# A change to a kernel

A Trainium2 kernel in Tile for eight cores. Each change is traced through the code before it is run; then its result is given, and at the end why.

## The inputs

From the reference program:

~~~python
D_MODEL = 1024
BATCH = 1
SEQ = 1024
DEPTH = 1
GDN_HEADS = 4
GDN_HEAD_DIM = 128
GDN_WIDTH = GDN_HEADS * GDN_HEAD_DIM
GDN_CONV = 4
GDN_CHUNK = 64
NSA_Q_HEADS = 8
NSA_KV_HEADS = 2
NSA_HEAD_DIM = 64
NSA_WIDTH = NSA_Q_HEADS * NSA_HEAD_DIM
NSA_KV_WIDTH = NSA_KV_HEADS * NSA_HEAD_DIM
NSA_CMP_LEN = 32
NSA_CMP_STRIDE = 16
NSA_CMP_HIDDEN = 256
NSA_SEL_LEN = 64
NSA_TOPN = 16
NSA_WINDOW = 512
NSA_QBLOCK = 64
NSA_FORCE_SCORE = 1e4
NEG_INF = -1e30
MIX_WIDTH = GDN_WIDTH + NSA_WIDTH
IN_SIZES = (GDN_WIDTH, GDN_WIDTH, GDN_WIDTH, GDN_WIDTH, GDN_HEADS, GDN_HEADS,
            NSA_WIDTH, NSA_KV_WIDTH, NSA_KV_WIDTH, NSA_KV_WIDTH, NSA_KV_WIDTH,
            NSA_KV_WIDTH, NSA_KV_WIDTH, 3 * NSA_Q_HEADS)
IN_WIDTH = 4 * GDN_WIDTH + 2 * GDN_HEADS + NSA_WIDTH + 6 * NSA_KV_WIDTH + 3 * NSA_Q_HEADS
D_FF = 2816
LN_EPS = 1e-5
RMS_EPS = 1e-6
L2_EPS = 1e-6
DN_ALPHA = (2 * DEPTH) ** 0.25
DN_BETA = (8 * DEPTH) ** -0.25
~~~

The reference program's inputs, by name, type and shape, before any split over the cores:

~~~text
x: bfloat16 [1, 1024, 1024]
ln1_g: bfloat16 [1, 1024]
ln1_b: bfloat16 [1, 1024]
ffn1_wg: bfloat16 [1, 1024, 2816]
ffn1_wu: bfloat16 [1, 1024, 2816]
ffn1_wd: bfloat16 [1, 2816, 1024]
w_in: bfloat16 [1, 1024, 3360]
gdn_conv_w: bfloat16 [1, 4, 1536]
gdn_a_log: bfloat16 [1, 4]
gdn_dt_bias: bfloat16 [1, 4]
gdn_norm_w: bfloat16 [1, 128]
nsa_cmp_pos_k: bfloat16 [1, 32, 64]
nsa_cmp_pos_v: bfloat16 [1, 32, 64]
nsa_cmp_k_w1: bfloat16 [1, 2048, 256]
nsa_cmp_k_w2: bfloat16 [1, 256, 64]
nsa_cmp_v_w1: bfloat16 [1, 2048, 256]
nsa_cmp_v_w2: bfloat16 [1, 256, 64]
w_out: bfloat16 [1, 1024, 1024]
ln2_g: bfloat16 [1, 1024]
ln2_b: bfloat16 [1, 1024]
ffn2_wg: bfloat16 [1, 1024, 2816]
ffn2_wu: bfloat16 [1, 1024, 2816]
ffn2_wd: bfloat16 [1, 2816, 1024]
ln3_g: bfloat16 [1, 1024]
ln3_b: bfloat16 [1, 1024]
~~~

## The kernel

This version passes the check below. Parts that the changes do not touch are left out, as marked.

~~~python
import numpy as np
import concourse.bass as bass
from concourse import mybir
from concourse.libnrt import PhysicalAddress, get_dma_mask_from_physical, logical_to_physical_core_id
from concourse.kernels.custom_comms.operand import DstId, remote_transfer
BF = mybir.dt.bfloat16
F32 = mybir.dt.float32
ACT = mybir.ActivationFunctionType
ALU = mybir.AluOpType
AX = mybir.AxisListType
NEG = -1e30
ALPHA = 2.0 ** 0.25
G8 = [list(range(8))]
G2 = [[0, 1], [2, 3], [4, 5], [6, 7]]
def input_shard_spec():
    return {
        "x": (None, ("core_a", "core_b"), None),
        "ffn1_wg": (None, None, "hbm"),
        "ffn1_wu": (None, None, "hbm"),
        "ffn1_wd": (None, "hbm", None),
        "ffn2_wg": (None, None, "hbm"),
        "ffn2_wu": (None, None, "hbm"),
        "ffn2_wd": (None, "hbm", None),
    }
def _consts():
# ... lines 26 to 28 left out
    ident = np.eye(128)
# ... lines 30 to 38 left out
    U = (i[:, None] <= i[None, :]).astype(bf)
# ... lines 40 to 56 left out
def kernel(tc, ins, outs):
# ... lines 58 to 67 left out
    pid_v = nc.vector.partition_id()
    half = pid_sp % 2
    with tc.manual_schedule(engines={mybir.EngineType.SP, mybir.EngineType.PE, mybir.EngineType.DVE, mybir.EngineType.Activation}), tc.sbuf_pool(name="wreg", bufs=1) as wp, tc.sbuf_pool(name="sb", bufs=1) as sb, \
# ... lines 71 to 73 left out
        def place(pool, base, phase, shape, dt, name, bufs=1):
            o = cur.get(phase, base)
            n = int(np.prod(shape[1:])) * mybir.dt.size(dt)
            n = (n + 31) // 32 * 32
            cur[phase] = o + n * bufs
            return lambda: pool.tile(list(shape), dt, name=name, tag=f"{phase}_{name}", offset=o, bufs=bufs)
        def ovt(phase, shape, dt, name):
            return place(ov, 0, f"ov{phase}", shape, dt, name)()
        def bank(name="pb", shape=(128, 512), dt=F32, tag="pb"):
            return pp.tile(list(shape), dt, name=name, tag=tag, bufs=4)
        def nbank(name="pn", shape=(128, 512), dt=F32):
            return bank(name, shape, dt, "pn")
        xo = ovt(1, [128, 2, 1024], BF, "xo")
        nc.sync.dma_start(out=xo[:, 0, :], in_=ins["x"][0, bass.ds(half * 128, 128), :])
        nc.sync.dma_start(out=xo[:, 1, :], in_=ins["x"][0, bass.ds(128 - half * 128, 128), :])
        cb = sb.tile([128, 12 * 128], BF, name="cb")
        nc.scalar.dma_start(out=cb[:, 0:128], in_=cb_d[:, 0:128])
        ident = cb[:, 0:128]
        trim, trimT, wm, wmT = (cb[:, 128 * (1 + k):128 * (2 + k)] for k in range(4))
        def lev(l):
            return cb[:, 128 * (5 + l):128 * (6 + l)]
        FC = [(0, 256), (256, 640), (640, 1024), (1024, 1408)]
        def load_ffn(L, behind=None, between=lambda n: None):
            wg, wu, off = [], [], 0
            for n, (a, b) in enumerate(FC):
                for lst, nm in ((wg, "wg"), (wu, "wu")):
                    t = wp.tile([128, 8, b - a], BF, name=f"{L}{nm}{n}", offset=off)
                    off += 8 * (b - a) * 2
                    dma = nc.sync.dma_start(out=t[:], in_=ins[f"{L}_{nm}"][0, :, a:b].rearrange("(k p) f -> p k f", p=128))
                    if behind is not None and len(wu) == 0 and len(wg) == 0:
                        after(dma, behind)
                    lst.append(t)
                between(n)
            wd = []
            for n, (a, b) in enumerate(((0, 6), (6, 11))):
                t = wp.tile([128, b - a, 1024], BF, name=f"{L}wd{n}", offset=off)
                off += (b - a) * 2048
                nc.sync.dma_start(out=t[:], in_=ins[f"{L}_wd"][0, a * 128:b * 128, :].rearrange("(k p) f -> p k f", p=128))
                wd.append(t)
            return wg, wu, wd
        U = sb.tile([128, 128], BF, name="U")
        mc = sb.tile([128, 64], BF, name="mc")
        mct = sb.tile([64, 128], BF, name="mct")
        cw = place(ov, 22016, "ov_cw", [4, 1536], BF, "cw")()
        lnr = rot.tile([32, 128], BF, name="lnr", bufs=1)
        pos = sb.tile([32, 2, 64], BF, name="pos")
        ga = sb.tile([128, 8], BF, name="ga")
        nw = sb.tile([128, 128], BF, name="nw")
        w2 = sb.tile([128, 2, 2, 64], BF, name="w2c")
        kall = sb.tile([128, 8, 2, 2, 128], BF, name="kall")
        vall = sb.tile([128, 8, 2, 2, 65], BF, name="vall")
        kwin = sb.tile([128, 4, 2, 128], BF, name="kwin")
        for t in (kall[64:128, :, 0], kwin[64:128]):
            nc.gpsimd.memset(t, 0.0)
        def small_loads(n):
# ... lines 129 to 141 left out
            if n == 3:
                dma(out=pos[:, 0, :], in_=ins["nsa_cmp_pos_k"][0, :, :])
                dma(out=pos[:, 1, :], in_=ins["nsa_cmp_pos_v"][0, :, :])
                for kd, s in enumerate("kv"):
                    dma(out=w2[:, kd], in_=ins[f"nsa_cmp_{s}_w2"][0, :, :].rearrange("(t r) d -> r t d", r=128))
                dma(out=kall[64:66, :, 0], in_=krow_d[bass.ds(pid_sp, 1), :, :].rearrange("o r (a c d) -> (o r) a c d", a=8, c=2))
                dma(out=kwin[64:66], in_=wrow_d[bass.ds(pid_sp, 1), :, :].rearrange("o r (a c d) -> (o r) a c d", a=4, c=2))
        W1 = load_ffn("ffn1", between=small_loads)
        R2 = 67584
        off = R2
        CH = [(2056, 3360), (1536, 2056), (512, 1024), (0, 512), (1024, 1536)]
        win = []
        for n, (a, b) in enumerate(CH):
            t = wp.tile([128, 8, b - a], BF, name=f"win{n}", offset=off)
            off += 8 * (b - a) * 2
            win.append(t)
        def load_win(n):
            a, b = CH[n]
            return nc.sync.dma_start(out=win[n][:], in_=ins["w_in"][0, :, a:b].rearrange("(k p) f -> p k f", p=128))
        def wcol(k, a, n):
            for i, (lo, hi) in enumerate(CH):
                if lo <= a and a + n <= hi:
                    return win[i][:, k, a - lo:a - lo + n]
            raise AssertionError
        lnp = {}
        def load_ln(nm):
            for s in ("g", "b"):
                t = sb.tile([128, 1024], BF, name=f"{nm}{s}", tag=f"ln{s}")
                nc.sync.dma_start(out=t[:], in_=ins[f"{nm}_{s}"][0:1, :].partition_broadcast(128))
                lnp[nm, s] = t
        def after(dma, inst):
            tc.add_manual_dep(dma.ins, inst.ins.name, mybir.DependencyInfo(mybir.DependencyClass.Sync, mybir.DependencyReason.DATA), reason="load pacing")
        load_ln("ln1")
        load_win(0)
        load_win(1)
        kown = sb.tile([128, 2, 2, 128], BF, name="kown")
        nc.gpsimd.memset(kown[64:128], 0.0)
        nc.gpsimd.memset(kown[64:66], 1.0)
        nc.gpsimd.memset(kown[64:65], 0.0)
        qT = sb.tile([128, 2, 4, 128], BF, name="qT")
        nc.gpsimd.memset(qT[64:128], 0.0)
        nc.gpsimd.memset(qT[64:65], 1.0)
        kcmp = sb.tile([128, 2, 64], BF, name="kcmp")
# ... lines 185 to 187 left out
        vown = sb.tile([128, 2, 2, 65], BF, name="vown")
        nc.gpsimd.memset(vown[:, :, :, 64:65], 1.0)
        vcmp = sb.tile([64, 2, 65], BF, name="vcmp")
        nc.gpsimd.memset(vcmp[:, :, 64:65], 1.0)
        mhalf = sb.tile([128, 8], F32, name="mhalf")
        nc.gpsimd.memset(mhalf[:], -0.5)
        ones_b = sb.tile([128, 128], BF, name="ones_b")
        nc.gpsimd.memset(ones_b[:], 1.0)
        one_b = sb.tile([128, 1], BF, name="one_b")
        nc.gpsimd.memset(one_b[:], 1.0)
        nm2 = sb.tile([128, 2, 3, 4, 2], BF, name="nm2")
        nc.gpsimd.memset(nm2[:], 1.0)
        def fslice(lst, f):
            for (a, b), t in zip(FC, lst):
                if a <= f * 128 < b:
                    return t, f * 128 - a
        def ffn(W, aT, hT, yo, early, hook=lambda f0: None):
            wg, wu, wd = W
            open_ = {}
            def up(f0, lo, hi):
# ... lines 208 to 215 left out
                if hi == 2:
                    pg, pu = open_.pop(f0)
                    sg = rot.tile([128, 2, 2, 128], BF, name="sg", tag="sg")
# ... lines 219 to 266 left out
        ea = sb.tile([128, 4], F32, name="ea")
        xa = ovt(1, [128, 1024], F32, "xa")
        cwT = sb.tile([128, 48, 1], BF, name="cwT")
        lnT = sb.tile([128, 4, 8], F32, name="lnT")
        dg = [place(wp, 0, "r1_mid", [128, 16, 128], BF, f"dg{i}") for i in range(3)]
        def setup(f0):
            if f0 == 0:
                nc.scalar.activation(ea[:], ga[:, 0:4], ACT.Exp)
            if f0 == 2:
                nc.vector.tensor_scalar(out=xa[:], in0=xo[:, 0, :], scalar1=2.0 * ALPHA, scalar2=None, op0=ALU.mult)
            if f0 == 4:
                pcw = nbank("pcw", (128, 12, 4), BF)
                for c in range(12):
                    nc.tensor.transpose(pcw[:, c, :], cw[:, c * 128:(c + 1) * 128], ident[0:4, 0:4])
                nc.vector.tensor_copy(out=cwT[:, :, 0], in_=pcw[:].rearrange("p a b -> p (a b)"))
                plr = nbank("plr", (128, 32), BF)
                nc.tensor.transpose(plr[:], lnr[:], ident[0:32, 0:32])
                nc.vector.tensor_copy(out=lnT[:].rearrange("p a b -> p (a b)"), in_=plr[:])
            i = {6: 0, 8: 1, 10: 2}.get(f0)
            if i is not None:
                dg[i] = dg[i]()
                nc.vector.tensor_tensor(out=dg[i][:], in0=ident.unsqueeze(1).broadcast_to([128, 16, 128]), in1=cwT[:, 16 * i:16 * i + 16].broadcast_to([128, 16, 128]), op=ALU.mult)
        ym = ffn(W1, lambda k, lo, hi: xT[:, k, lo * 128:hi * 128], hT1, yo, 0, setup)
        p2p(yr[:], lambda me: [(me ^ 1, yo[:], yr[:])])
        eps_of = {"ln1": 4e-5, "ln2": 1e-5, "ln3": 4e-5}
        def norm(y, halves, nm):
            st = rot.tile([128, 2, 6], F32, name="bnst", tag="bnst")
            for n in range(2):
                halves(n)
                nc.vector.bn_stats(out=st[:, n, :], in_=y[:, n * 512:(n + 1) * 512])
            mv = rot.tile([128, 2], F32, name="mv", tag="mv")
            nc.vector.bn_aggr(out=mv[:], in_=st[:])
            rs = rot.tile([128, 2], F32, name="rs", tag="rs")
            nc.vector.tensor_scalar(out=rs[:, 0:1], in0=mv[:, 1:2], scalar1=eps_of[nm], scalar2=None, op0=ALU.add)
            nc.gpsimd.tensor_tensor(out=rs[:, 0:1], in0=rs[:, 0:1], in1=mhalf[:, 0:1], op=ALU.pow)
            nc.vector.scalar_tensor_tensor(out=rs[:, 1:2], in0=mv[:, 0:1], scalar=-1.0, in1=rs[:, 0:1], op0=ALU.mult, op1=ALU.mult)
            xh = rot.tile([128, 1024], BF, name="xh", tag="xh", bufs=1)
            nc.scalar.activation(xh[:, 0:384], y[:, 0:384], ACT.Identity, scale=rs[:, 0:1], bias=rs[:, 1:2])
            nc.vector.tensor_scalar(out=xh[:, 384:1024], in0=y[:, 384:1024], scalar1=mv[:, 0:1], scalar2=rs[:, 0:1], op0=ALU.subtract, op1=ALU.mult)
            return xh
        def affine(xbf, xh, nm):
            nc.vector.tensor_tensor(out=xbf[:], in0=xh[:], in1=lnp[nm, "g"][:], op=ALU.mult)
            nc.vector.tensor_tensor(out=xbf[:], in0=xbf[:], in1=lnp[nm, "b"][:], op=ALU.add)
        def affine_T(dst, xh, i):
            pts = [bank("pt", (128, 4, 128), BF) for _ in range(2)]
            for k in (4, 0, 5, 1, 6, 2, 7, 3):
                nc.tensor.transpose(pts[k // 4][:, k % 4, :], xh[:, k * 128:(k + 1) * 128], ident)
            for k in (4, 0, 5, 1, 6, 2, 7, 3):
                g, b = lnT[:, i, k:k + 1], lnT[:, i + 1, k:k + 1]
                if k < 4:
                    nc.scalar.activation(dst(k), pts[0][:, k, :], ACT.Identity, scale=g, bias=b)
                else:
                    nc.vector.tensor_scalar(out=dst(k), in0=pts[1][:, k - 4, :], scalar1=g, scalar2=b, op0=ALU.mult, op1=ALU.add)
        y1 = ovt(1, [128, 1024], F32, "y1")
        got = nc.vector.tensor_tensor(out=xa[:], in0=xa[:], in1=yr[:], op=ALU.add)
        after(load_win(2), got)
        load_win(3)
        xh = norm(y1, lambda n: nc.vector.tensor_tensor(out=y1[:, n * 512:(n + 1) * 512], in0=ym[n][:], in1=xa[:, n * 512:(n + 1) * 512], op=ALU.add), "ln1")
        hal = ovt(2, [128, 10, 8, 19], BF, "hal")
        nc.vector.memset(hal[:, 0], 0.0)
        nc.vector.memset(hal[:, 9], 0.0)
        kc2 = ovt(2, [128, 2, 3, 144], BF, "kc2")
        x1T = sb.tile([128, 8, 147], BF, name="x1T")
        affine_T(lambda k: x1T[:, k, 3:131], xh, 0)
        hs = sb.tile([128, 8, 19], BF, name="hs")
        nc.vector.tensor_copy(out=hs[:, :, 0:16], in_=x1T[:, :, 3:19])
        nc.vector.tensor_copy(out=hs[:, :, 16:19], in_=x1T[:, :, 128:131])
        def allgather(dsts_srcs):
            with tc.collective(replica_groups=G8, shared_outs=[d for d, _ in dsts_srcs], sems=1) as cc:
                tot = 0
                for d, s in dsts_srcs:
                    tot += cc.remote_dma_broadcast_einops(d, s, remote_sem=cc.sems[0], repeat="R p f -> S p R f")
                cc.wait_inc(cc.sems[0], tot, acquire=[d for d, _ in dsts_srcs])
        allgather([(hal[:, 1:9].rearrange("p r k t -> p r (k t)"), hs[:].rearrange("p k t -> p (k t)"))])
        xown = lambda k: x1T[:, k, 3:131]
# ... lines 342 to 348 left out
        for i, c in enumerate((2952, 3208)):
            for k in range(8):
                nc.tensor.matmul(pv[:, i].rearrange("p a b -> p (a b)"), lhsT=xown(k), rhs=wcol(k, c, 128), start=(k == 0), stop=(k == 7))
        nc.scalar.copy(out=vown[:, :, :, 0:64], in_=pv[:])
        allgather([(kall[0:64].rearrange("p r a b c -> p r (a b c)"), kown[0:64].rearrange("p a b c -> p (a b c)")),
                   (vall[:].rearrange("p r a b c -> p r (a b c)"), vown[:].rearrange("p a b c -> p (a b c)"))])
        pga = bank("pga", (128, 32))
        for i, (c, n) in enumerate(((2048, 8), (3336, 24))):
            for k in range(8):
                nc.tensor.matmul(pga[:, 8 * i:8 * i + n], lhsT=xown(k), rhs=wcol(k, c, n), start=(k == 0), stop=(k == 7))
        pq = nbank("pq", (128, 4, 128))
        for j in range(4):
            for k in range(8):
                nc.tensor.matmul(pq[:, j, :], lhsT=wcol(k, 2056 + j * 128, 128), rhs=xown(k), start=(k == 0), stop=(k == 7))
        tt = sb.tile([128, 32], F32, name="tt")
        nc.vector.tensor_scalar(out=tt[:], in0=pga[:], scalar1=-1.0, scalar2=None, op0=ALU.mult)
        nc.vector.tensor_tensor(out=tt[:, 4:8], in0=pga[:, 4:8], in1=ga[:, 4:8], op=ALU.add)
        sp = sb.tile([128, 32], F32, name="sp")
        nc.scalar.activation(sp[:], tt[:], ACT.Softplus)
        qv = qT[0:64].rearrange("p v (j h) t -> p (v j) h t", h=2)
        nc.scalar.mul(out=qv[:, :, 0, :], in_=pq[0:64], mul=0.125)
        g = sb.tile([128, 4], F32, name="g")
        nc.vector.scalar_tensor_tensor(out=g[:], in0=sp[:, 4:8], scalar=-1.0, in1=ea[:], op0=ALU.mult, op1=ALU.mult)
        def split3(x, n, name):
            t = sb.tile([128, 3, n], BF, name=name)
            r = sb.tile([128, n], F32, name=name + "r")
            nc.vector.tensor_copy(out=t[:, 0], in_=x)
            for i in (1, 2):
                nc.vector.tensor_tensor(out=r[:], in0=(x if i == 1 else r[:]), in1=t[:, i - 1], op=ALU.subtract)
                nc.vector.tensor_copy(out=t[:, i], in_=r[:])
            return t
        g3 = split3(g[:], 4, "g3")
        ar = sb.tile([128, 5, 4], F32, name="ar")
        nc.vector.tensor_scalar(out=ar[:, 0], in0=sp[:, 0:4], scalar1=-1.0, scalar2=None, op0=ALU.mult)
        def cumulate():
            pgc = bank("pgc", (128, 2, 4))
            for r, w in enumerate((U, ones_b)):
                for i in range(3):
                    nc.tensor.matmul(pgc[:, r, :], lhsT=w[:], rhs=g3[:, i], start=(i == 0), stop=(i == 2))
            nc.vector.tensor_copy(out=ar[:, 3:5], in_=pgc[:])
            nc.vector.tensor_tensor(out=ar[:, 1], in0=ar[:, 0], in1=ar[:, 3], op=ALU.add)
            nc.vector.tensor_tensor(out=ar[:, 2], in0=ar[:, 4], in1=ar[:, 3], op=ALU.subtract)
            nc.vector.tensor_scalar(out=ngc[:], in0=ar[:, 3], scalar1=-1.0, scalar2=None, op0=ALU.mult)
            v8 = sb.tile([128, 2, 4], F32, name="v8")
            nc.vector.tensor_copy(out=v8[:, 0], in_=ar[:, 1])
            nc.vector.tensor_copy(out=v8[:, 1], in_=ar[:, 3])
            return split3(v8[:].rearrange("p a b -> p (a b)"), 8, "v3")
        ngc = sb.tile([128, 4], F32, name="ngc")
        zs = sb.tile([128, 4, 128], BF, name="zs")
        def project_z():
            pz = bank("pz")
            for k in range(8):
                nc.tensor.matmul(pz[:], lhsT=xown(k), rhs=wcol(k, 1536, 512), start=(k == 0), stop=(k == 7))
            nc.scalar.activation(zs[:].rearrange("p h d -> p (h d)"), pz[:], ACT.Silu)
            nc.vector.tensor_tensor(out=zs[:], in0=zs[:], in1=nw[:].unsqueeze(1).broadcast_to([128, 4, 128]), op=ALU.mult)
        mid = lambda shape, dt, name, bufs=1: place(wp, 0, "r1_mid", shape, dt, name, bufs=bufs)
        t3 = lambda shape, dt, name: place(ov, 8192, "ov3", shape, dt, name)()
        w1 = mid([128, 2, 16, 256], BF, "w1c")()
        cv = mid([128, 12, 128], BF, "cv")()
        raw = ovt(2, [128, 12, 131], BF, "raw")
        nc.vector.tensor_scalar(out=qv[:, :, 1, :], in0=pq[64:128], scalar1=0.125, scalar2=None, op0=ALU.mult)
        got = nc.vector.tensor_copy(out=x1T[:, :, 0:3], in_=hal[:, bass.ds(pid_v, 1), :, 16:19].rearrange("p o k t -> p (o k) t"))
        nc.vector.tensor_copy(out=x1T[:, :, 131:147], in_=hal[:, bass.ds(pid_v + 2, 1), :, 0:16].rearrange("p o k t -> p (o k) t"))
        after(load_win(4), got)
        def project(i):
            for c0, m in ((4 * i, 3), (4 * i + 3, 1)):
                pr = bank("pr", (128, 3, 131))
                for j in range(m):
                    for k in range(8):
                        nc.tensor.matmul(pr[:, j, :], lhsT=wcol(k, (c0 + j) * 128, 128), rhs=x1T[:, k, 0:131], start=(k == 0), stop=(k == 7))
                if m == 3:
                    nc.vector.tensor_copy(out=raw[:, c0:c0 + m, :], in_=pr[:, 0:m])
                else:
                    nc.scalar.copy(out=raw[:, c0:c0 + m, :], in_=pr[:, 0:m])
        def conv(i):
            pcv = bank("pcv", (128, 4, 128))
            for j in range(4):
                for t in range(4):
                    nc.tensor.matmul(pcv[:, j, :], lhsT=dg[i][:, 4 * j + t, :], rhs=raw[:, 4 * i + j, t:t + 128], start=(t == 0), stop=(t == 3))
            nc.scalar.activation(cv[:, 4 * i:4 * i + 4, :], pcv[:], ACT.Silu)
        sq = t3([128, 2, 4, 128], BF, "sq")
        rn = sb.tile([128, 2, 4], F32, name="rn")
        def norms(i, src):
            nc.vector.tensor_tensor(out=sq[:, i], in0=src, in1=src, op=ALU.mult)
            pss = bank("pss", (128, 4))
            for h in range(4):
                nc.tensor.matmul(pss[:, h:h + 1], lhsT=sq[:, i, h, :], rhs=one_b[:], start=True, stop=True)
            nc.vector.tensor_scalar(out=rn[:, i], in0=pss[:], scalar1=1e-6, scalar2=None, op0=ALU.add)
            nc.gpsimd.tensor_tensor(out=rn[:, i], in0=rn[:, i], in1=mhalf[:, 0:4], op=ALU.pow)
        HP = (slice(0, 2), slice(2, 4))
        ib = ident.unsqueeze(1).broadcast_to([128, 4, 128])
        cp = (lambda out, in_: nc.vector.tensor_copy(out=out, in_=in_), lambda out, in_: nc.scalar.copy(out=out, in_=in_))
        PT = sb.tile([128, 4, 128], BF, name="PT")
        Us = sb.tile([128, 4, 128], BF, name="Us")
        nW = sb.tile([128, 4, 128], BF, name="nW")
        QS = sb.tile([128, 4, 128], BF, name="QS")
        So = sb.tile([128, 4, 128], BF, name="So")
        ogd = sb.tile([128, 4, 128], BF, name="ogd")
        gte = sb.tile([128, 24], F32, name="gte")
        gate = gte[:].rearrange("p (v g b) -> p b v g", v=2, b=3)
        keep = {}
        vwin = sb.tile([128, 4, 2, 65], BF, name="vwin")
        def window():
            for s in range(4):
                keep["win"] = nc.vector.tensor_copy(out=kwin[0:64, s], in_=kall[0:64, bass.ds((pid_v + (4 + s)) % 8, 1), 1].rearrange("p o c d -> p (o c) d"))
                nc.vector.tensor_copy(out=vwin[:, s], in_=vall[:, bass.ds((pid_v + (4 + s)) % 8, 1), 1].rearrange("p o c d -> p (o c) d"))
            for kd, s in enumerate("kv"):
                dma = nc.sync.dma_start(out=w1[:, kd], in_=ins[f"nsa_cmp_{s}_w1"][0, :, :].rearrange("(p r) h -> r p h", r=128))
                if kd == 0:
                    after(dma, keep["win"])
        def gdn():
            qcT, kcT = cv[:, 0:4], cv[:, 4:8]
            project(1)
            v3 = cumulate()
            project(0)
            conv(1)
            norms(1, kcT)
            E = [t3([128, 4, 128], BF, n) for n in ("EL", "EP")]
            EL, EP = E
            pE = [bank("pel", (128, 4, 128)) for _ in range(2)]
            for a in range(2):
                for h in range(4):
                    for i in range(3):
                        nc.tensor.matmul(pE[a][:, h, :], lhsT=v3[:, i, 4 * a + h:4 * a + h + 1].broadcast_to([128, 128]), rhs=ident, start=(i == 0), stop=False)
                    nc.tensor.matmul(pE[a][:, h, :], lhsT=ident, rhs=trimT, start=False, stop=True)
            conv(0)
            project(2)
            window()
            rkb = sb.tile([128, 4], BF, name="rkb")
            nc.vector.tensor_copy(out=rkb[:], in_=rn[:, 1])
            pbc = bank("pbc", (128, 4, 128))
            for h in range(4):
                nc.tensor.matmul(pbc[:, h, :], lhsT=rkb[:, h:h + 1].broadcast_to([128, 128]), rhs=ident, start=True, stop=True)
            knT = t3([128, 4, 128], BF, "knT")
            nc.vector.tensor_tensor(out=knT[:], in0=kcT, in1=pbc[:], op=ALU.mult)
            conv(2)
            pkk = bank("pkk", (128, 4, 128))
            for h in range(4):
                nc.tensor.matmul(pkk[:, h, :], lhsT=knT[:, h, :], rhs=knT[:, h, :], start=True, stop=True)
            project_z()
            for a in range(2):
                for h in range(4):
                    nc.scalar.activation(E[a][:, h, :], pE[a][:, h, :], ACT.Exp, bias=ngc[:, h:h + 1])
            sc = sb.tile([128, 5, 4, 1], F32, name="sc")
            nc.scalar.activation(sc[:].rearrange("p a b o -> p (a b o)"), ar[:].rearrange("p a b -> p (a b)"), ACT.Exp)
            nc.scalar.activation(gte[:], sp[:, 8:32], ACT.Exp, scale=-1.0)
            norms(0, qcT)
            LT = t3([128, 4, 128], BF, "LT")
            nc.vector.tensor_tensor(out=LT[:], in0=pkk[:], in1=EL[:], op=ALU.mult)
            nB = []
            for l in range(7):
                t = t3([128, 4, 128], BF, f"nB{l}")
                eng = nc.vector if l < 3 else nc.gpsimd
                eng.tensor_tensor(out=t[:], in0=LT[:], in1=lev(l).unsqueeze(1).broadcast_to([128, 4, 128]), op=ALU.mult)
                if l == 0:
# ... lines 504 to 506 left out
            XT = [nB[0][:, HP[a]] for a in range(2)]
            X = []
            for a in range(2):
                px = bank("px", (128, 2, 128), BF)
                for h in range(2):
                    nc.tensor.transpose(px[:, h, :], XT[a][:, h, :], ident)
                x = mk["X"][a]()
                cp[a](x[:], px[:])
                X.append(x)
            for i in (1, 2):
                nc.vector.tensor_tensor(out=sc[:, i, :, 0], in0=sc[:, i, :, 0], in1=rn[:, 1], op=ALU.mult)
            yield 1
            rhsT = mid([128, 4, 256], BF, "rhsT")()
            kd_ = mid([128, 4, 128], BF, "kd")()
            qe = mid([128, 4, 128], BF, "qe")()
            glI = mid([128, 4, 128], BF, "glI")()
            b4 = lambda i: sc[:, i].broadcast_to([128, 4, 128])
            def side(l):
                if l == 2:
                    pm = nbank("pm", (128, 4, 128))
                    for h in range(4):
                        nc.tensor.matmul(pm[:, h, :], lhsT=knT[:, h, :], rhs=qcT[:, h, :], start=True, stop=True)
                    nc.vector.tensor_tensor(out=PT[:], in0=pm[:], in1=EP[:], op=ALU.mult)
                if l in (3, 4, 5):
                    c0 = {3: 8, 4: 4, 5: 0}[l]
                    pn = nbank("pn", (128, 4, 128), BF)
                    for h in range(4):
                        nc.tensor.transpose(pn[:, h, :], cv[:, c0 + h, :], ident)
                    if l == 3:
                        nc.vector.tensor_tensor(out=rhsT[:, :, 0:128], in0=pn[:], in1=b4(0), op=ALU.mult)
                        nc.vector.tensor_tensor(out=glI[:], in0=ib, in1=b4(4), op=ALU.mult)
                    elif l == 4:
                        nc.vector.tensor_tensor(out=rhsT[:, :, 128:256], in0=pn[:], in1=b4(1), op=ALU.mult)
                        nc.vector.tensor_tensor(out=kd_[:], in0=pn[:], in1=b4(2), op=ALU.mult)
                    else:
                        nc.vector.tensor_tensor(out=qe[:], in0=pn[:], in1=b4(3), op=ALU.mult)
            for l in range(1, 7):
                Z = []
                for a in range(2):
                    pz_ = bank("pZ", (128, 2, 128))
                    nc.tensor.matmul(pz_[:], lhsT=ident, rhs=ib[:, 0:2], start=True, stop=True)
                    for h in range(2):
                        nc.tensor.matmul(pz_[:, h, :], lhsT=nB[l][:, 2 * a + h, :], rhs=X[a][:, h, :], start=False, stop=True, skip_group_check=True)
                    z = mk["Z"][a]()
                    cp[1](z[:], pz_[:])
                    Z.append(z)
                side(l)
                yield 1
                nX, nXT = [], []
                for a in range(2):
                    if l < 6:
                        pxx = bank("pxx", (128, 2, 128))
                        for h in range(2):
                            nc.tensor.matmul(pxx[:, h, :], lhsT=XT[a][:, h, :], rhs=Z[a][:, h, :], start=True, stop=True)
                        x = mk["X"][a]()
                        cp[1](x[:], pxx[:])
                        nX.append(x)
                    pxt = bank("pxt", (128, 2, 128))
                    for h in range(2):
                        nc.tensor.matmul(pxt[:, h, :], lhsT=Z[a][:, h, :], rhs=XT[a][:, h, :], start=True, stop=True)
                    xt = mk["XT"][a]()
                    cp[1 if l < 6 else a](xt[:], pxt[:])
                    nXT.append(xt)
                X, XT = nX, nXT
                yield 1
            MB = [mid([128, 2, 2, 128], BF, f"MB{a}")() for a in range(2)]
            mball = [place(wp, R2 + 29184, "r2_m", [128, 8, 2, 2, 128], BF, f"mball{a}")() for a in range(2)]
            for a in range(2):
                puw = bank("puw", (128, 2, 2, 128))
                for h in range(2):
                    nc.tensor.matmul(puw[:, h].rearrange("p a b -> p (a b)"), lhsT=XT[a][:, h, :], rhs=rhsT[:, 2 * a + h, :], start=True, stop=True)
                nc.scalar.mul(out=nW[:, HP[a]], in_=puw[:, :, 1], mul=-1.0)
                nc.vector.tensor_copy(out=Us[:, HP[a]], in_=puw[:, :, 0])
# ... lines 580 to 619 left out
            rq = sb.tile([128, 4], F32, name="rq")
            nc.vector.tensor_scalar(out=rq[:], in0=rn[:, 0], scalar1=float(128.0 ** -0.5), scalar2=None, op0=ALU.mult)
            osq = rot.tile([128, 4, 128], BF, name="osq", tag="osq", bufs=1)
            oss = sb.tile([128, 4], F32, name="oss")
# ... lines 624 to 626 left out
            orr = sb.tile([128, 4, 1], F32, name="orr")
# ... lines 628 to 632 left out
        onsa = sb.tile([128, 8, 64], BF, name="onsa")
        def branch_tiles(br, kv):
            if br == 1:
                return [(kown[:, 0, kv, :], vown[:, 0, kv, :], trim, trimT, 128)] + \
                       [(kall[:, j, 0, kv, :], vall[:, j, 0, kv, :], None, None, 128) for j in range(7)]
            if br == 2:
                return [(kown[:, 1, kv, :], vown[:, 1, kv, :], trim, trimT, 128)] + \
                       [(kwin[:, s, kv, :], vwin[:, s, kv, :], wm if s == 0 else None, wmT if s == 0 else None, 128) for s in range(4)]
            return [(kcmp[:, kv, :], vcmp[:, kv, :], mc[:], mct[:], 64)]
        mx = sb.tile([128, 2, 4, 2, 8], F32, name="mx")
        mm = sb.tile([128, 2, 3, 4], F32, name="mm")
        x1 = sb.tile([128, 1024], BF, name="x1", tag="x1")
# ... lines 645 to 659 left out
        def maxima_cmp(kv):
            pS = nbank("pSc", (128, 4, 64))
            for gq in range(4):
                nc.tensor.matmul(pS[:, gq, :], lhsT=qT[:, kv, gq, :], rhs=kcmp[:, kv, :], start=True, stop=False)
                nc.tensor.matmul(pS[:, gq, :], lhsT=ident, rhs=mc[:], start=False, stop=True)
            nc.vector.tensor_reduce(out=mm[:, kv, 0], in_=pS[:], axis=AX.X, op=ALU.max)
            nc.vector.tensor_scalar(out=nm2[:, kv, 0, :, 1], in0=mm[:, kv, 0], scalar1=-1e29, scalar2=-1.0, op0=ALU.max, op1=ALU.mult)
        mkpe = place(wp, R2 + 16384, "r2_pe", [128, 4, 128], BF, "pe", bufs=4)
        obs = {}
        def prep(br, kv):
            pr_ = nbank("pmr", (128, 4, 128))
            for gq in range(4):
                nc.tensor.matmul(pr_[64:66, gq, :], lhsT=nm2[:, kv, br, gq, :], rhs=ident, start=True, stop=True)
            qa = rot.tile([128, 4, 128], BF, name="qa", tag="qa")
            nc.vector.tensor_copy(out=qa[:], in_=qT[:, kv])
            nc.scalar.copy(out=qa[64:66], in_=pr_[64:66])
            return qa
        def finish(br, kv, po):
            cf = rot.tile([128, 4, 1], F32, name="cf", tag="cf")
            nc.vector.tensor_scalar(out=cf[:, :, 0], in0=po[:, :, 64], scalar1=1e-30, scalar2=None, op0=ALU.max)
            nc.vector.reciprocal(out=cf[:], in_=cf[:])
            nc.vector.tensor_tensor(out=cf[:, :, 0], in0=cf[:, :, 0], in1=gate[:, br, kv], op=ALU.mult)
            ob = rot.tile([128, 4, 64], F32, name="ob", tag="ob", bufs=3)
            nc.vector.tensor_tensor(out=ob[:], in0=po[:, :, 0:64], in1=cf[:].broadcast_to([128, 4, 64]), op=ALU.mult)
            if kv in obs:
                last = len(obs[kv][1]) == 2
                dst = onsa[:, 4 * kv:4 * kv + 4, :] if last else ob[:]
                nc.vector.tensor_tensor(out=dst, in0=obs[kv][0][:], in1=ob[:], op=ALU.add)
            obs[kv] = (ob, obs.get(kv, (None, []))[1] + [br])
        def attend(order):
            steps = [(o, i) for o in order for i in range(len(branch_tiles(*o)))]
            D = 2
# ... lines 692 to 718 left out
        def nsa():
# ... lines 720 to 725 left out
            for kd in range(2):
                nc.tensor.transpose(ppos[:, kd, :], pos[:, kd, :], ident[0:32, 0:32])
            for kd in range(2):
                for par in range(2):
                    nc.vector.tensor_copy(out=kc2[par * 64:(par + 1) * 64, kd, 2, 0:32].rearrange("p (a b) -> p a b", b=2)[:, :, 0], in_=ppos[:, kd, :].rearrange("p (a b) -> p a b", b=2)[:, :, par])
            for kv in range(2):
                nc.vector.tensor_copy(out=kc2[0:64, :, kv, :], in_=pc[kv * 64:(kv + 1) * 64, :, :])
                nc.scalar.copy(out=kc2[64:128, :, kv, 0:143], in_=pc[kv * 64:(kv + 1) * 64, :, 1:144])
            wo = place(wp, R2, "r2_wo", [128, 8, 1024], BF, "wo")()
            keep["wo"] = wo
            nc.sync.dma_start(out=wo[:], in_=ins["w_out"][0, :, :].rearrange("(k p) f -> p k f", p=128))
            yield
            m0 = maxima(0, 2)
            for _ in range(4):
# ... lines 740 to 751 left out
            pcol = sb.tile([128, 4, 1], F32, name="pcol")
            nc.vector.tensor_copy(out=pcol[:], in_=ph[:, :, 16:17])
            hx = sb.tile([128, 4, 16], F32, name="hx")
            nc.vector.tensor_tensor(out=hx[:], in0=ph[:, :, 0:16], in1=pcol[:].broadcast_to([128, 4, 16]), op=ALU.add)
            h2 = sb.tile([128, 4, 16], F32, name="h2")
# ... lines 757 to 760 left out
            h3 = sb.tile([128, 4, 16], F32, name="h3")
# ... lines 762 to 765 left out
            hg = sb.tile([128, 4, 16], BF, name="hg")
# ... lines 767 to 771 left out
            cown = sb.tile([64, 2, 16], BF, name="cown")
            nc.vector.tensor_copy(out=cown[:], in_=pcm[:])
            call = sb.tile([64, 8, 2, 2, 8], BF, name="call")
# ... lines 775 to 786 left out
            vcT = sb.tile([64, 2, 64], BF, name="vcT")
# ... lines 788 to 797 left out
        other = nsa()
# ... lines 799 to 801 left out
        for _ in other:
# ... lines 803 to 806 left out
        mixT = sb.tile([128, 8, 128], BF, name="mixT", tag="mixT")
# ... lines 808 to 812 left out
        nc.scalar.copy(out=mixT[:, 4:8], in_=pmx[:, 4:8])
        nc.vector.tensor_copy(out=mixT[:, 0:4], in_=pmx[:, 0:4])
        y2 = ovt(4, [128, 1024], F32, "y2")
        pw = [nbank("pwo") for _ in range(2)]
        for n in range(2):
            for i, k in enumerate((4, 5, 6, 7, 0, 1, 2, 3)):
                nc.tensor.matmul(pw[n][:], lhsT=mixT[:, k, :], rhs=wo[:, k, n * 512:(n + 1) * 512], start=(i == 0), stop=(i == 7))
        xh2 = norm(y2, lambda n: nc.vector.scalar_tensor_tensor(out=y2[:, n * 512:(n + 1) * 512], in0=x1[:, n * 512:(n + 1) * 512], scalar=ALPHA, in1=pw[n][:], op0=ALU.mult, op1=ALU.add), "ln2")
        x2T = ovt(4, [128, 2, 8, 128], BF, "x2T")
        affine_T(lambda k: x2T[:, 0, k, :], xh2, 2)
        p2p(x2T[:, 1], lambda me: [(me ^ 1, x2T[:, 0], x2T[:, 1])])
        x2 = sb.tile([128, 8, 128], BF, name="x2", tag="mixT").rearrange("p a b -> p (a b)")
        affine(x2, xh2, "ln2")
        load_ln("ln3")
        hT2 = ovt(4, [128, 11, 256], BF, "hT2")
        yo2 = ovt(4, [128, 1024], BF, "yo2")
# ... lines 829 to 836 left out
        x3 = sb.tile([128, 1024], BF, name="x3", tag="x1")
# ... lines 838 to 842 left out
~~~

## The check

Each version is built for the chip and then run in the instruction-level simulator with its race detector on. The run must end, and the outputs must be finite and agree with the reference within bounds. A version can fail by a data race, a semaphore race, a deadlock, NaN or inf, wrong values, a read of memory that it has not written, or a refusal by the build. The simulator fills memory that was never written with NaN and refuses most reads of bytes that still belong to an earlier tile. Tile gives a tile its slot at its first write; tiles of one tag take their slots in the order in which the code first writes them, while other ready work may be reordered; a deadlock over slots is found when the kernel is built. The race detector takes semaphore waits and drains, with what follows from them, as order. Queue order serves between TensorE's matmuls and transposes, except in the row-tile case below; on another engine it does not order a compute instruction's write after an earlier compute instruction's read, whatever the distance. It also counts as data races, when nothing orders them, two engines on one PSUM bank and 32-partition quadrant, reads included; two matmuls from different row tiles of one tiling mode into one bank and quadrant; and two Pool instructions in which different Q7 cores both read or both write the same 16 partitions, the cores being counted from each operand's start partition. A wait on an engine's compute instruction covers its earlier compute instructions. Most reads of SBUF or PSUM bytes last written under another tensor's name are refused, padding included.

## Change 1, to the kernel above

~~~diff
--- before.py
+++ after.py
@@ -149,7 +149,7 @@
         W1 = load_ffn("ffn1", between=small_loads)
         R2 = 67584
         off = R2
-        CH = [(2056, 3360), (1536, 2056), (512, 1024), (0, 512), (1024, 1536)]
+        CH = [(2056, 2824), (2824, 3360), (1536, 2056), (512, 1024), (0, 512), (1024, 1536)]
         win = []
         for n, (a, b) in enumerate(CH):
             t = wp.tile([128, 8, b - a], BF, name=f"win{n}", offset=off)
@@ -171,8 +171,6 @@
                 lnp[nm, s] = t
         def after(dma, inst):
             tc.add_manual_dep(dma.ins, inst.ins.name, mybir.DependencyInfo(mybir.DependencyClass.Sync, mybir.DependencyReason.DATA), reason="load pacing")
-        load_ln("ln1")
-        load_win(0)
         load_win(1)
         kown = sb.tile([128, 2, 2, 128], BF, name="kown")
         nc.gpsimd.memset(kown[64:128], 0.0)
@@ -278,7 +276,7 @@
                 pcw = nbank("pcw", (128, 12, 4), BF)
                 for c in range(12):
                     nc.tensor.transpose(pcw[:, c, :], cw[:, c * 128:(c + 1) * 128], ident[0:4, 0:4])
-                nc.vector.tensor_copy(out=cwT[:, :, 0], in_=pcw[:].rearrange("p a b -> p (a b)"))
+                nc.vector.tensor_scalar(out=cwT[:, :, 0], in0=pcw[:].rearrange("p a b -> p (a b)"), scalar1=0.5, scalar2=None, op0=ALU.mult)
                 plr = nbank("plr", (128, 32), BF)
                 nc.tensor.transpose(plr[:], lnr[:], ident[0:32, 0:32])
                 nc.vector.tensor_copy(out=lnT[:].rearrange("p a b -> p (a b)"), in_=plr[:])
@@ -319,8 +317,9 @@
                     nc.vector.tensor_scalar(out=dst(k), in0=pts[1][:, k - 4, :], scalar1=g, scalar2=b, op0=ALU.mult, op1=ALU.add)
         y1 = ovt(1, [128, 1024], F32, "y1")
         got = nc.vector.tensor_tensor(out=xa[:], in0=xa[:], in1=yr[:], op=ALU.add)
-        after(load_win(2), got)
-        load_win(3)
+        after(load_win(3), got)
+        load_win(0)
+        load_win(4)
         xh = norm(y1, lambda n: nc.vector.tensor_tensor(out=y1[:, n * 512:(n + 1) * 512], in0=ym[n][:], in1=xa[:, n * 512:(n + 1) * 512], op=ALU.add), "ln1")
         hal = ovt(2, [128, 10, 8, 19], BF, "hal")
         nc.vector.memset(hal[:, 0], 0.0)
@@ -356,17 +355,34 @@
         for i, (c, n) in enumerate(((2048, 8), (3336, 24))):
             for k in range(8):
                 nc.tensor.matmul(pga[:, 8 * i:8 * i + n], lhsT=xown(k), rhs=wcol(k, c, n), start=(k == 0), stop=(k == 7))
-        pq = nbank("pq", (128, 4, 128))
-        for j in range(4):
-            for k in range(8):
-                nc.tensor.matmul(pq[:, j, :], lhsT=wcol(k, 2056 + j * 128, 128), rhs=xown(k), start=(k == 0), stop=(k == 7))
+        raw = ovt(2, [128, 12, 131], BF, "raw")
+        got = nc.vector.tensor_copy(out=x1T[:, :, 0:3], in_=hal[:, bass.ds(pid_v, 1), :, 16:19].rearrange("p o k t -> p (o k) t"))
+        nc.vector.tensor_copy(out=x1T[:, :, 131:147], in_=hal[:, bass.ds(pid_v + 2, 1), :, 0:16].rearrange("p o k t -> p (o k) t"))
+        after(load_win(5), got)
+        load_win(2)
+        def project(i):
+            for c0, m in ((4 * i, 3), (4 * i + 3, 1)):
+                pr = bank("pr", (128, 3, 131))
+                for j in range(m):
+                    for k in range(8):
+                        nc.tensor.matmul(pr[:, j, :], lhsT=wcol(k, (c0 + j) * 128, 128), rhs=x1T[:, k, 0:131], start=(k == 0), stop=(k == 7))
+                if m == 3:
+                    nc.vector.tensor_copy(out=raw[:, c0:c0 + m, :], in_=pr[:, 0:m])
+                else:
+                    nc.scalar.copy(out=raw[:, c0:c0 + m, :], in_=pr[:, 0:m])
         tt = sb.tile([128, 32], F32, name="tt")
         nc.vector.tensor_scalar(out=tt[:], in0=pga[:], scalar1=-1.0, scalar2=None, op0=ALU.mult)
         nc.vector.tensor_tensor(out=tt[:, 4:8], in0=pga[:, 4:8], in1=ga[:, 4:8], op=ALU.add)
         sp = sb.tile([128, 32], F32, name="sp")
         nc.scalar.activation(sp[:], tt[:], ACT.Softplus)
-        qv = qT[0:64].rearrange("p v (j h) t -> p (v j) h t", h=2)
-        nc.scalar.mul(out=qv[:, :, 0, :], in_=pq[0:64], mul=0.125)
+        tiny = sb.tile([128, 1], F32, name="tiny")
+        table = lambda f: nc.scalar.activation(tiny[:], mhalf[:, 0:1], f)
+        table(ACT.Tanh)
+        project(1)
+        pq = nbank("pq", (128, 4, 128))
+        for j in range(4):
+            for k in range(8):
+                nc.tensor.matmul(pq[:, j, :], lhsT=wcol(k, 2056 + j * 128, 128), rhs=xown(k), start=(k == 0), stop=(k == 7))
         g = sb.tile([128, 4], F32, name="g")
         nc.vector.scalar_tensor_tensor(out=g[:], in0=sp[:, 4:8], scalar=-1.0, in1=ea[:], op0=ALU.mult, op1=ALU.mult)
         def split3(x, n, name):
@@ -380,52 +396,43 @@
         g3 = split3(g[:], 4, "g3")
         ar = sb.tile([128, 5, 4], F32, name="ar")
         nc.vector.tensor_scalar(out=ar[:, 0], in0=sp[:, 0:4], scalar1=-1.0, scalar2=None, op0=ALU.mult)
-        def cumulate():
-            pgc = bank("pgc", (128, 2, 4))
-            for r, w in enumerate((U, ones_b)):
-                for i in range(3):
-                    nc.tensor.matmul(pgc[:, r, :], lhsT=w[:], rhs=g3[:, i], start=(i == 0), stop=(i == 2))
-            nc.vector.tensor_copy(out=ar[:, 3:5], in_=pgc[:])
-            nc.vector.tensor_tensor(out=ar[:, 1], in0=ar[:, 0], in1=ar[:, 3], op=ALU.add)
-            nc.vector.tensor_tensor(out=ar[:, 2], in0=ar[:, 4], in1=ar[:, 3], op=ALU.subtract)
-            nc.vector.tensor_scalar(out=ngc[:], in0=ar[:, 3], scalar1=-1.0, scalar2=None, op0=ALU.mult)
-            v8 = sb.tile([128, 2, 4], F32, name="v8")
-            nc.vector.tensor_copy(out=v8[:, 0], in_=ar[:, 1])
-            nc.vector.tensor_copy(out=v8[:, 1], in_=ar[:, 3])
-            return split3(v8[:].rearrange("p a b -> p (a b)"), 8, "v3")
         ngc = sb.tile([128, 4], F32, name="ngc")
+        pgc = bank("pgc", (128, 2, 4))
+        for r, w in enumerate((U, ones_b)):
+            for i in range(3):
+                nc.tensor.matmul(pgc[:, r, :], lhsT=w[:], rhs=g3[:, i], start=(i == 0), stop=(i == 2))
+        nc.vector.tensor_copy(out=ar[:, 2:4], in_=pgc[:])
+        nc.vector.tensor_tensor(out=ar[:, 1], in0=ar[:, 0], in1=ar[:, 2], op=ALU.add)
+        nc.vector.tensor_scalar(out=ngc[:], in0=ar[:, 2], scalar1=-1.0, scalar2=None, op0=ALU.mult)
+        v3 = split3(ar[:, 1:3].rearrange("p a b -> p (a b)"), 8, "v3")
+        nc.vector.tensor_tensor(out=ar[:, 4], in0=ar[:, 3], in1=ar[:, 2], op=ALU.subtract)
+        qv = qT[0:64].rearrange("p v (j h) t -> p (v j) h t", h=2)
+        for h in range(2):
+            nc.scalar.mul(out=qv[:, :, h, :], in_=pq[h * 64:(h + 1) * 64], mul=0.125)
         zs = sb.tile([128, 4, 128], BF, name="zs")
+        def silu2(out, u):
+            th = rot.tile([128, 512], F32, name="th", tag="th", bufs=1)
+            nc.scalar.activation(th[:], u, ACT.Tanh)
+            nc.vector.scalar_tensor_tensor(out=out, in0=th[:], scalar=1.0, in1=u, op0=ALU.add, op1=ALU.mult)
         def project_z():
-            pz = bank("pz")
+            pz = nbank("pz")
             for k in range(8):
                 nc.tensor.matmul(pz[:], lhsT=xown(k), rhs=wcol(k, 1536, 512), start=(k == 0), stop=(k == 7))
-            nc.scalar.activation(zs[:].rearrange("p h d -> p (h d)"), pz[:], ACT.Silu)
-            nc.vector.tensor_tensor(out=zs[:], in0=zs[:], in1=nw[:].unsqueeze(1).broadcast_to([128, 4, 128]), op=ALU.mult)
+            th = rot.tile([128, 512], F32, name="thz", tag="th", bufs=1)
+            nc.scalar.activation(th[:], pz[:], ACT.Tanh, scale=0.5)
+            fz = zs[:].rearrange("p h d -> p (h d)")
+            nc.vector.scalar_tensor_tensor(out=fz, in0=th[:], scalar=1.0, in1=pz[:], op0=ALU.add, op1=ALU.mult)
+            nc.vector.scalar_tensor_tensor(out=zs[:], in0=zs[:], scalar=0.5, in1=nw[:].unsqueeze(1).broadcast_to([128, 4, 128]), op0=ALU.mult, op1=ALU.mult)
         mid = lambda shape, dt, name, bufs=1: place(wp, 0, "r1_mid", shape, dt, name, bufs=bufs)
         t3 = lambda shape, dt, name: place(ov, 8192, "ov3", shape, dt, name)()
         w1 = mid([128, 2, 16, 256], BF, "w1c")()
         cv = mid([128, 12, 128], BF, "cv")()
-        raw = ovt(2, [128, 12, 131], BF, "raw")
-        nc.vector.tensor_scalar(out=qv[:, :, 1, :], in0=pq[64:128], scalar1=0.125, scalar2=None, op0=ALU.mult)
-        got = nc.vector.tensor_copy(out=x1T[:, :, 0:3], in_=hal[:, bass.ds(pid_v, 1), :, 16:19].rearrange("p o k t -> p (o k) t"))
-        nc.vector.tensor_copy(out=x1T[:, :, 131:147], in_=hal[:, bass.ds(pid_v + 2, 1), :, 0:16].rearrange("p o k t -> p (o k) t"))
-        after(load_win(4), got)
-        def project(i):
-            for c0, m in ((4 * i, 3), (4 * i + 3, 1)):
-                pr = bank("pr", (128, 3, 131))
-                for j in range(m):
-                    for k in range(8):
-                        nc.tensor.matmul(pr[:, j, :], lhsT=wcol(k, (c0 + j) * 128, 128), rhs=x1T[:, k, 0:131], start=(k == 0), stop=(k == 7))
-                if m == 3:
-                    nc.vector.tensor_copy(out=raw[:, c0:c0 + m, :], in_=pr[:, 0:m])
-                else:
-                    nc.scalar.copy(out=raw[:, c0:c0 + m, :], in_=pr[:, 0:m])
         def conv(i):
             pcv = bank("pcv", (128, 4, 128))
             for j in range(4):
                 for t in range(4):
                     nc.tensor.matmul(pcv[:, j, :], lhsT=dg[i][:, 4 * j + t, :], rhs=raw[:, 4 * i + j, t:t + 128], start=(t == 0), stop=(t == 3))
-            nc.scalar.activation(cv[:, 4 * i:4 * i + 4, :], pcv[:], ACT.Silu)
+            silu2(cv[:, 4 * i:4 * i + 4, :].rearrange("p a b -> p (a b)"), pcv[:].rearrange("p a b -> p (a b)"))
         sq = t3([128, 2, 4, 128], BF, "sq")
         rn = sb.tile([128, 2, 4], F32, name="rn")
         def norms(i, src):
@@ -454,45 +461,37 @@
                 nc.vector.tensor_copy(out=vwin[:, s], in_=vall[:, bass.ds((pid_v + (4 + s)) % 8, 1), 1].rearrange("p o c d -> p (o c) d"))
             for kd, s in enumerate("kv"):
                 dma = nc.sync.dma_start(out=w1[:, kd], in_=ins[f"nsa_cmp_{s}_w1"][0, :, :].rearrange("(p r) h -> r p h", r=128))
-                if kd == 0:
-                    after(dma, keep["win"])
         def gdn():
             qcT, kcT = cv[:, 0:4], cv[:, 4:8]
-            project(1)
-            v3 = cumulate()
+            conv(1)
             project(0)
-            conv(1)
             norms(1, kcT)
+            rkb = sb.tile([128, 4], BF, name="rkb")
+            nc.vector.tensor_copy(out=rkb[:], in_=rn[:, 1])
             E = [t3([128, 4, 128], BF, n) for n in ("EL", "EP")]
             EL, EP = E
-            pE = [bank("pel", (128, 4, 128)) for _ in range(2)]
-            for a in range(2):
+            def decay(a):
+                pE = bank("pE", (128, 4, 128))
                 for h in range(4):
                     for i in range(3):
-                        nc.tensor.matmul(pE[a][:, h, :], lhsT=v3[:, i, 4 * a + h:4 * a + h + 1].broadcast_to([128, 128]), rhs=ident, start=(i == 0), stop=False)
-                    nc.tensor.matmul(pE[a][:, h, :], lhsT=ident, rhs=trimT, start=False, stop=True)
-            conv(0)
-            project(2)
-            window()
-            rkb = sb.tile([128, 4], BF, name="rkb")
-            nc.vector.tensor_copy(out=rkb[:], in_=rn[:, 1])
+                        nc.tensor.matmul(pE[:, h, :], lhsT=v3[:, i, 4 * a + h:4 * a + h + 1].broadcast_to([128, 128]), rhs=ident, start=(i == 0), stop=False)
+                    nc.tensor.matmul(pE[:, h, :], lhsT=ident, rhs=trimT, start=False, stop=True)
+                for h in range(4):
+                    nc.scalar.activation(E[a][:, h, :], pE[:, h, :], ACT.Exp, bias=ngc[:, h:h + 1])
+            decay(0)
             pbc = bank("pbc", (128, 4, 128))
             for h in range(4):
                 nc.tensor.matmul(pbc[:, h, :], lhsT=rkb[:, h:h + 1].broadcast_to([128, 128]), rhs=ident, start=True, stop=True)
             knT = t3([128, 4, 128], BF, "knT")
             nc.vector.tensor_tensor(out=knT[:], in0=kcT, in1=pbc[:], op=ALU.mult)
-            conv(2)
+            conv(0)
             pkk = bank("pkk", (128, 4, 128))
             for h in range(4):
                 nc.tensor.matmul(pkk[:, h, :], lhsT=knT[:, h, :], rhs=knT[:, h, :], start=True, stop=True)
-            project_z()
-            for a in range(2):
-                for h in range(4):
-                    nc.scalar.activation(E[a][:, h, :], pE[a][:, h, :], ACT.Exp, bias=ngc[:, h:h + 1])
+            project(2)
             sc = sb.tile([128, 5, 4, 1], F32, name="sc")
             nc.scalar.activation(sc[:].rearrange("p a b o -> p (a b o)"), ar[:].rearrange("p a b -> p (a b)"), ACT.Exp)
             nc.scalar.activation(gte[:], sp[:, 8:32], ACT.Exp, scale=-1.0)
-            norms(0, qcT)
             LT = t3([128, 4, 128], BF, "LT")
             nc.vector.tensor_tensor(out=LT[:], in0=pkk[:], in1=EL[:], op=ALU.mult)
             nB = []
@@ -513,8 +512,9 @@
                 x = mk["X"][a]()
                 cp[a](x[:], px[:])
                 X.append(x)
-            for i in (1, 2):
+            for i in (1, 4):
                 nc.vector.tensor_tensor(out=sc[:, i, :, 0], in0=sc[:, i, :, 0], in1=rn[:, 1], op=ALU.mult)
+            window()
             yield 1
             rhsT = mid([128, 4, 256], BF, "rhsT")()
             kd_ = mid([128, 4, 128], BF, "kd")()
@@ -522,7 +522,12 @@
             glI = mid([128, 4, 128], BF, "glI")()
             b4 = lambda i: sc[:, i].broadcast_to([128, 4, 128])
             def side(l):
+                if l == 1:
+                    conv(2)
+                    decay(1)
+                    norms(0, qcT)
                 if l == 2:
+                    project_z()
                     pm = nbank("pm", (128, 4, 128))
                     for h in range(4):
                         nc.tensor.matmul(pm[:, h, :], lhsT=knT[:, h, :], rhs=qcT[:, h, :], start=True, stop=True)
@@ -534,12 +539,12 @@
                         nc.tensor.transpose(pn[:, h, :], cv[:, c0 + h, :], ident)
                     if l == 3:
                         nc.vector.tensor_tensor(out=rhsT[:, :, 0:128], in0=pn[:], in1=b4(0), op=ALU.mult)
-                        nc.vector.tensor_tensor(out=glI[:], in0=ib, in1=b4(4), op=ALU.mult)
+                        nc.vector.tensor_tensor(out=glI[:], in0=ib, in1=b4(3), op=ALU.mult)
                     elif l == 4:
                         nc.vector.tensor_tensor(out=rhsT[:, :, 128:256], in0=pn[:], in1=b4(1), op=ALU.mult)
-                        nc.vector.tensor_tensor(out=kd_[:], in0=pn[:], in1=b4(2), op=ALU.mult)
+                        nc.vector.tensor_tensor(out=kd_[:], in0=pn[:], in1=b4(4), op=ALU.mult)
                     else:
-                        nc.vector.tensor_tensor(out=qe[:], in0=pn[:], in1=b4(3), op=ALU.mult)
+                        nc.vector.tensor_tensor(out=qe[:], in0=pn[:], in1=b4(2), op=ALU.mult)
             for l in range(1, 7):
                 Z = []
                 for a in range(2):
@@ -550,8 +555,6 @@
                     z = mk["Z"][a]()
                     cp[1](z[:], pz_[:])
                     Z.append(z)
-                side(l)
-                yield 1
                 nX, nXT = [], []
                 for a in range(2):
                     if l < 6:
@@ -568,7 +571,8 @@
                     cp[1 if l < 6 else a](xt[:], pxt[:])
                     nXT.append(xt)
                 X, XT = nX, nXT
-                yield 1
+                side(l)
+                yield 2
             MB = [mid([128, 2, 2, 128], BF, f"MB{a}")() for a in range(2)]
             mball = [place(wp, R2 + 29184, "r2_m", [128, 8, 2, 2, 128], BF, f"mball{a}")() for a in range(2)]
             for a in range(2):
@@ -731,6 +735,7 @@
             for kv in range(2):
                 nc.vector.tensor_copy(out=kc2[0:64, :, kv, :], in_=pc[kv * 64:(kv + 1) * 64, :, :])
                 nc.scalar.copy(out=kc2[64:128, :, kv, 0:143], in_=pc[kv * 64:(kv + 1) * 64, :, 1:144])
+            load_ln("ln1")
             wo = place(wp, R2, "r2_wo", [128, 8, 1024], BF, "wo")()
             keep["wo"] = wo
             nc.sync.dma_start(out=wo[:], in_=ins["w_out"][0, :, :].rearrange("(k p) f -> p k f", p=128))
@@ -817,6 +822,7 @@
         for n in range(2):
             for i, k in enumerate((4, 5, 6, 7, 0, 1, 2, 3)):
                 nc.tensor.matmul(pw[n][:], lhsT=mixT[:, k, :], rhs=wo[:, k, n * 512:(n + 1) * 512], start=(i == 0), stop=(i == 7))
+        table(ACT.Silu)
         xh2 = norm(y2, lambda n: nc.vector.scalar_tensor_tensor(out=y2[:, n * 512:(n + 1) * 512], in0=x1[:, n * 512:(n + 1) * 512], scalar=ALPHA, in1=pw[n][:], op0=ALU.mult, op1=ALU.add), "ln2")
         x2T = ovt(4, [128, 2, 8, 128], BF, "x2T")
         affine_T(lambda k: x2T[:, 0, k, :], xh2, 2)
~~~

### Trace

1. The diff, hunk by hunk.
 - `CH`: six chunks replace five; the `win` tiles and `wcol` indices change.
 - `load_ln("ln1")` and `load_win(0)` leave the early loads; `load_win(1)` stays.
 - `cwT`: the copy becomes a multiply by 0.5.
 - After `got` on `xa`: `load_win(3)`, `load_win(0)`, `load_win(4)`.
 - After `pga`: `raw`, the halo copies, `load_win(5)`, `load_win(2)`, `project`, `tiny`, `table`, `project(1)`, then `pq`.
 - `cumulate` is inlined; `ar` rows are reordered; both `qv` halves go to ScalarE; `silu2`, the tag `th` and a new `project_z` on tag `pn` appear.
 - `window` drops a pacing dependency and moves; `gdn` is reordered with `decay`.
 - `sc` indices 2, 3, 4 are permuted; `side` gains work; yields change.
 - `load_ln("ln1")` enters `nsa`; `table(ACT.Silu)` comes before `norm` of `y2`.

2. Layout of `win`. The widths are 768, 536, 520, 512, 512, 512, at 16 bytes a column. Offsets from R2: win0 0 to 12288, win1 to 20864, win2 to 29184, win3 to 37376, win4 to 45568, win5 to 53760. The old total was (1304+520+3·512)·16 = 53760, so the region does not grow. `wo` (16384 bytes at R2) covers win0 and part of win1. `mball` at R2+29184 starts exactly at win3. `r2_pe` ends at R2+20480, inside win1. No printed tile of R2 covers win2, so a later `project_z` is not overwritten by one of these.

3. Does every `wcol` call find a chunk that holds its columns?
 - `(2952,128)` and `(3208,128)` lie in (2824, 3360), win1.
 - `(3336,24)` ends at 3360, win1.
 - `(2056+j*128,128)` ends at 2568, win0.
 - `(1536,512)` ends at 2048, win2.
 - `(2048,8)` ends at 2056, win2, columns 512 to 519.
 - `project(i)` reads 0 to 1535, win4, win3, win5.
 No assertion is raised.

4. Are the chunks written before their first reads? The printed load calls, in code order, are `load_win(1)`, then `after(load_win(3), got)`, `load_win(0)`, `load_win(4)`, later `after(load_win(5), got)`, `load_win(2)`. Each of the six appears once.
 - win1 is loaded before the `pv` matmuls. Good.
 - win0 is loaded before `pq`. Good.
 - win3 is loaded before `project(1)`, win4 before `project(0)`, win5 before `project(2)`. Good.
 - win2 is read first by `pga`: `for i, (c, n) in enumerate(((2048, 8), (3336, 24)))`, with `rhs=wcol(k, c, n)`. Trip i=0, k=0 reads `win[2][:, 0, 512:520]`; k=4 reads `win[2][:, 4, 512:520]`; k=7 reads `win[2][:, 7, 512:520]`. Trip i=1 reads win1.
 - The statement `load_win(2)` stands after this loop, behind `after(load_win(5), got)`.
 In the old code (1536, 2056) was chunk 1, loaded by the early `load_win(1)`. The new list gives index 1 to (2824, 3360), and the retained `load_win(1)` loads that chunk instead.

5. Could something else fill win2 before `pga`? The old kernel's five loads are all printed, and the diff adds no load in a left-out line. Lines 342 to 348 are unchanged, and the old code needed no load there. The W1 tiles end at 67584, exactly R2, so no printed earlier tile covers win2 either. The `win2` tile gets its slot only at its first write, and eight matmuls read it before any write in the code. A dependency tracker reading accesses in code order would see no writer for those reads; the later DMA would be ordered after them as a write after a read. So `pga[:, 0:8]` is formed from memory nobody has written, on every core and on every schedule. The simulator holds NaN there and the check names such a read as a failure.

6. What lies downstream? `tt[:, 4:8]` and `tt[:, 0:4]` come from `pga[:, 0:8]`, so `sp`, `g`, `g3`, `ar` and the whole delta-rule branch depend on it. NaN would spread, but the unwritten read comes before any arithmetic result.

7. Are the halved convolution weights matched? With u = z/2, `silu2` forms (tanh(u)+1)·u = z·sigmoid(z), the wanted Silu. `project_z` forms (tanh(z/2)+1)·z, then multiplies by 0.5 and `nw`: also Silu times weight. Each `scalar_tensor_tensor` has one PSUM input at most, in agreement with the Trainium skill's PSUM page, which allows VectorE only one tensor input from PSUM. Closed.

8. Are the `ar` rows permuted consistently? Row 2 holds the running sum, row 3 the total, row 4 total minus running sum. `v3` splits rows 1 and 2, the same pair that `v8` held. `glI` moves 4 to 3, `kd_` 2 to 4, `qe` 3 to 2, and the `rn` product (1,2) becomes (1,4). The printed uses agree; lines 580 to 632 are left out.

9. Do the moved PSUM tiles risk a slot cycle? `pga` (tag `pb`) is read by `tt` before `project(1)` takes its two `pr` banks. `pq` is the only tile that waits across `pgc`, and it has the other tag. In `side(1)`, `pcv`, `pE` and `pss` are each consumed before the next. In `side(2)`, `pz` is consumed before `pm`. Tag `th` has one slot, and each `th` is read immediately after its write. No printed cycle. What `nsa` holds over its yields is partly left out.

10. Moved producers: `decay(1)` writes EP at l=1, before `pm` uses it at l=2. `conv(2)` at l=1 precedes the transposes of `cv[:, 8:12]` at l=3. `window()` precedes the first yield. The yields total 1 + 6·2 = 13, formerly 1 + 12·1. `load_ln("ln1")` now sits in `nsa`; its consumer is in a left-out line. `tiny` is written from `mhalf`, which the early memset fills.

11. Weighing. The arithmetic changes close, the column lookups succeed and the printed slot orders close. The fault of step 4 is certain: `wcol(k, 2048, 8)` reaches win2 before `load_win(2)` has been written in the code. It is met in the first `pga` matmul, ahead of any NaN in an output. The forecast is a refused read of memory never written; a build-time rejection of the unallocated tile is the less likely form.

Verdict before the run: it reads memory that it has not written, or goes out of bounds (chance of passing: 3 in 100).

### Result

The version read memory that it had not written, or went out of bounds.

~~~text
concourse.bass_interp.WorkerFailure: Worker process crashed during simulation: 1 (exit code 1), 2 (exit code 1), 3 (exit code 1), 4 (exit code 1), 6 (exit code 1)
Worker 1 raised RuntimeError: Attempt to read data for sbuf tensor win2_174 (id: 32) accessed memory that's uninitialized
(The other workers' errors are in this exception's `raised`, and on stderr.)
~~~

## Trying a fix

Steps 4 and 5 found this: worker 1's `win2_174` is chunk (1536, 2056), of which `pga` reads columns 2048 to 2055 before `load_win(2)`. Those eight columns need an earlier load. Starting chunk 0 at 2048 provides it, since `load_win(0)` precedes `pga`, and the load for `project_z` stays late.

~~~diff
--- before.py
+++ after.py
@@ -150,5 +150,5 @@
         R2 = 67584
         off = R2
-        CH = [(2056, 2824), (2824, 3360), (1536, 2056), (512, 1024), (0, 512), (1024, 1536)]
+        CH = [(2048, 2824), (2824, 3360), (1536, 2048), (512, 1024), (0, 512), (1024, 1536)]
         win = []
         for n, (a, b) in enumerate(CH):
~~~

`wcol(k, 2048, 8)` now finds win0, written before `pga`; win2 serves only `project_z`, after its load. The widths 776, 536 and 512 still end at 29184, so win3 and `mball` keep their places. `pga` now waits for win0, whose load waits only for the earlier `got`. The build already passed, so slot cycles are unlikely; a race or wrong value behind the first fault, in left-out lines, is the main risk. Chance of passing: 77 in 100.

The patched version passed the check.

The run confirms that starting chunk 0 at 2048 cures the fault; the patched version was not run on a chip. In it `pga` waits for the load of 776 columns. The forecast's "whose load waits only for the earlier `got`" is inexact: `after(load_win(3), got)` binds `load_win(3)`, and `load_win(0)` follows it on SP. Moving `load_win(2)` up beside `load_win(1)` would be another way (not run).

## Why change 1 failed

The rule, that a version can fail by a read of memory that it has not written, comes from the check. Before the change the chunk (1536, 2056) had index 1, so the early `load_win(1)` wrote the columns that `pga` reads.

A chip would be harmed as well (not run): the matmul would use whatever bytes lie there, since the weights arrive only by the later DMA, and `pga[:, 0:8]` would be wrong unless those bytes happened to be the right weights.

The trace in hindsight. The forecast was right; steps 4 and 5 decided it. The message settles the last step's doubt that the build might reject the tile first. The patched version passed with the rest of the change in place, which agrees with the conclusions of steps 7 to 10.

One false detail, in step 8: "lines 580 to 632 are left out". Lines 620 to 623 and 627 of that range are printed; none of them reads `ar` or `sc`, so the step's conclusion stands. Steps 8, 9 and 10 lean partly on left-out lines and say so.

To carry over. When a list of load chunks is split, follow every integer index into it (here each `load_win(n)`) and, for each lookup by column, check that the chunk it now selects is loaded before that read, including narrow slices at a chunk's edge.
